# A change to a kernel

A Trainium2 kernel in Tile for eight cores. Each change is traced through the code before it is run; then its result is given, and at the end why.

## The reference

~~~python
import math
import jax, jax.numpy as jnp
from jax import lax
import numpy as np
D_MODEL = 1024
BATCH = 1
SEQ = 512
DEPTH = 1
ATTN_HEAD_DIM = 64
ATTN_Q_HEADS = 16
ATTN_KV_HEADS = 2
ATTN_GROUP = ATTN_Q_HEADS // ATTN_KV_HEADS
ATTN_WIDTH = ATTN_Q_HEADS * ATTN_HEAD_DIM
ATTN_KV_WIDTH = ATTN_KV_HEADS * ATTN_HEAD_DIM
WINDOW = 128
ATTN_BLOCK = 128
HGRN_EXPAND = 128
HGRN_HEADS = D_MODEL // HGRN_EXPAND
HGRN_K = HGRN_EXPAND
HGRN_V = D_MODEL // HGRN_HEADS
HGRN_KEY_WIDTH = HGRN_HEADS * HGRN_K
HGRN_WIDTH = HGRN_HEADS * HGRN_V
CHUNK = 64
FFN_HIDDEN = -(-(8 * D_MODEL) // (3 * 256)) * 256
EPS = 1e-6
NEG_INF = -1e30
IN_SPLITS = (ATTN_WIDTH, ATTN_KV_WIDTH, ATTN_KV_WIDTH,
             HGRN_KEY_WIDTH, HGRN_KEY_WIDTH, HGRN_WIDTH, HGRN_WIDTH,
             D_MODEL, D_MODEL)
IN_WIDTH = sum(IN_SPLITS)
kernel_name = "hybrid_swa_sink_hgrn2_gated_block"
def rmsnorm(x, g):
    xf = x.astype(jnp.float32)
    y = xf * lax.rsqrt(jnp.mean(xf * xf, axis=-1, keepdims=True) + EPS)
    return (y * g.astype(jnp.float32)).astype(x.dtype)
def split_columns(p):
    idx = np.cumsum(np.array(IN_SPLITS))[:-1].tolist()
    return jnp.split(p, idx, axis=-1)
def sliding_window_sink_attention(q, k, v, sinks):
    B, S = q.shape[0], q.shape[1]
    nb = S // ATTN_BLOCK
    qb = q.reshape(B, nb, ATTN_BLOCK, ATTN_KV_HEADS, ATTN_GROUP, ATTN_HEAD_DIM)
    kb = k.reshape(B, nb, ATTN_BLOCK, ATTN_KV_HEADS, ATTN_HEAD_DIM)
    vb = v.reshape(B, nb, ATTN_BLOCK, ATTN_KV_HEADS, ATTN_HEAD_DIM)
    def with_prev(t):
        prev = jnp.concatenate([jnp.zeros_like(t[:, :1]), t[:, :-1]], axis=1)
        return jnp.concatenate([prev, t], axis=2)
    kw, vw = with_prev(kb), with_prev(vb)
    scale = 1.0 / math.sqrt(ATTN_HEAD_DIM)
    scores = jnp.einsum('bnqhgd,bnkhd->bnhgqk', qb, kw).astype(jnp.float32) * scale
    qi = jnp.arange(ATTN_BLOCK)[:, None]
    kj = jnp.arange(2 * ATTN_BLOCK)[None, :]
    rel = qi + ATTN_BLOCK - kj
    key_pos = jnp.arange(nb)[:, None, None] * ATTN_BLOCK - ATTN_BLOCK + kj[None]
    valid = (rel >= 0)[None] & (rel < WINDOW)[None] & (key_pos >= 0)
    scores = jnp.where(valid[None, :, None, None], scores, NEG_INF)
    sink = jnp.broadcast_to(
        sinks.astype(jnp.float32).reshape(1, 1, ATTN_KV_HEADS, ATTN_GROUP, 1, 1),
        scores.shape[:-1] + (1,))
    probs = jax.nn.softmax(jnp.concatenate([scores, sink], axis=-1), axis=-1)[..., :-1]
    out = jnp.einsum('bnhgqk,bnkhd->bnqhgd', probs.astype(v.dtype), vw)
    return out.reshape(B, S, ATTN_WIDTH)
def hgrn2_chunkwise(q, k, v, log_f):
    B, S, H, K = q.shape
    V = v.shape[-1]
    n = S // CHUNK
    def to_chunks(t):
        return t.reshape(B, n, CHUNK, H, t.shape[-1]).transpose(1, 0, 3, 2, 4)
    causal = jnp.tril(jnp.ones((CHUNK, CHUNK), dtype=bool))
    def step(state, inp):
        qc, kc, vc, gc = inp
        b = jnp.cumsum(gc, axis=2)
        b_mid = b[:, :, CHUNK // 2 - 1:CHUNK // 2]
        b_last = b[:, :, -1:]
        a = jnp.einsum('bhck,bhsk->bhcs', qc * jnp.exp(b - b_mid), kc * jnp.exp(b_mid - b))
        a = jnp.where(causal, a, 0.0)
        o = (jnp.einsum('bhcs,bhsv->bhcv', a, vc)
             + jnp.einsum('bhck,bhkv->bhcv', qc * jnp.exp(b), state))
        state = (jnp.exp(b_last)[:, :, 0, :, None] * state
                 + jnp.einsum('bhsk,bhsv->bhkv', kc * jnp.exp(b_last - b), vc))
        return state, o
    s0 = jnp.zeros((B, H, K, V), jnp.float32)
    _, o = lax.scan(step, s0, (to_chunks(q), to_chunks(k), to_chunks(v), to_chunks(log_f)))
    return o.transpose(1, 0, 3, 2, 4).reshape(B, S, H, V)
def hgrn2_branch(hq, hf, hi, hg, lb, norm_g):
    B, S = hq.shape[0], hq.shape[1]
    fp = hf.astype(jnp.float32)
    log_f = jnp.log(lb + (1.0 - lb) * jax.nn.sigmoid(fp))
    k = (1.0 - lb) * jax.nn.sigmoid(-fp)
    q = jax.nn.silu(hq.astype(jnp.float32))
    shp_k = (B, S, HGRN_HEADS, HGRN_K)
    o = hgrn2_chunkwise(q.reshape(shp_k), k.reshape(shp_k),
                        hi.astype(jnp.float32).reshape(B, S, HGRN_HEADS, HGRN_V),
                        log_f.reshape(shp_k))
    o = o * lax.rsqrt(jnp.mean(o * o, axis=-1, keepdims=True) + EPS)
    o = o.reshape(B, S, HGRN_WIDTH) * norm_g.astype(jnp.float32)
    o = o * jax.nn.sigmoid(hg.astype(jnp.float32))
    return o.astype(hq.dtype)
def setup_float32(seed: int = 0) -> dict:
    key = jax.random.key(0)
    ks = jax.random.split(key, 20)
    D, F = D_MODEL, FFN_HIDDEN
    nrm = lambda k, shape, fan_in: jax.random.normal(k, shape, jnp.float32) * fan_in ** -0.5
    gain = lambda k, shape: 1.0 + 0.05 * jax.random.normal(k, shape, jnp.float32)
    return {
        "x": jax.random.normal(ks[0], (BATCH, SEQ, D), jnp.float32),
        "norm_mix_g": gain(ks[1], (DEPTH, D)),
        "w_in": nrm(ks[2], (DEPTH, D, IN_WIDTH), D),
        "b_in": 0.01 * jax.random.normal(ks[3], (DEPTH, IN_WIDTH), jnp.float32),
        "attn_sinks": 0.5 * jax.random.normal(ks[4], (DEPTH, ATTN_Q_HEADS), jnp.float32),
        "hgrn_lb_logits": gain(ks[5], (DEPTH + 1, HGRN_KEY_WIDTH)),
        "hgrn_norm_g": gain(ks[6], (DEPTH, HGRN_WIDTH)),
        "w_branch_attn": nrm(ks[7], (DEPTH, ATTN_WIDTH, D), ATTN_WIDTH),
        "w_branch_hgrn": nrm(ks[8], (DEPTH, HGRN_WIDTH, D), HGRN_WIDTH),
        "w_out": nrm(ks[9], (DEPTH, D, D), D),
        "norm_ffn_g": gain(ks[10], (DEPTH, D)),
        "w_ffn_gate": nrm(ks[11], (DEPTH, D, F), D),
        "w_ffn_up": nrm(ks[12], (DEPTH, D, F), D),
        "w_ffn_down": nrm(ks[13], (DEPTH, F, D), F),
        "norm_final_g": gain(ks[14], (D,)),
    }
def reference_float32(x, norm_mix_g, w_in, b_in, attn_sinks, hgrn_lb_logits, hgrn_norm_g,
              w_branch_attn, w_branch_hgrn, w_out, norm_ffn_g, w_ffn_gate, w_ffn_up,
              w_ffn_down, norm_final_g):
    lb_all = jnp.cumsum(jax.nn.softmax(hgrn_lb_logits.astype(jnp.float32), axis=0), axis=0)
    h = x
    for layer in range(DEPTH):
        u = rmsnorm(h, norm_mix_g[layer])
        p = jnp.einsum('bsd,de->bse', u, w_in[layer]) + b_in[layer]
        aq, ak, av, hq, hf, hi, hg, gate_a, gate_b = split_columns(p)
        y_attn = sliding_window_sink_attention(aq, ak, av, attn_sinks[layer])
        y_hgrn = hgrn2_branch(hq, hf, hi, hg, lb_all[layer], hgrn_norm_g[layer])
        ya = jnp.einsum('bse,ed->bsd', y_attn, w_branch_attn[layer])
        yb = jnp.einsum('bse,ed->bsd', y_hgrn, w_branch_hgrn[layer])
        merged = jax.nn.sigmoid(gate_a) * ya + jax.nn.sigmoid(gate_b) * yb
        h = h + jnp.einsum('bsd,de->bse', merged, w_out[layer])
        u = rmsnorm(h, norm_ffn_g[layer])
        z = (jax.nn.silu(jnp.einsum('bsd,df->bsf', u, w_ffn_gate[layer]))
             * jnp.einsum('bsd,df->bsf', u, w_ffn_up[layer]))
        h = h + jnp.einsum('bsf,fd->bsd', z, w_ffn_down[layer])
    return rmsnorm(h, norm_final_g)
_drawn_inputs = setup_float32
def setup_float32(seed=0):
    import zlib
    import numpy as np
    out = dict(_drawn_inputs(seed))
    spreads = {}
    factors = {'b_in': 5.456, 'attn_sinks': 8.0, 'hgrn_lb_logits': 8.0, 'hgrn_norm_g': 3.5}
    for name, (base, spread) in spreads.items():
        noise = np.random.default_rng([zlib.crc32(name.encode()), seed]).standard_normal(out[name].shape)
        drawn = base * np.exp(spread * noise) if base else spread * noise
        out[name] = __import__('jax').numpy.asarray(drawn.astype(out[name].dtype))
    for name, factor in factors.items():
        out[name] = (out[name] * factor).astype(out[name].dtype)
    return out
def setup_inputs():
    return {k: jnp.asarray(v).astype(jnp.bfloat16) for k, v in setup_float32(0).items()}
def reference(**inputs):
    out = reference_float32(**{k: v.astype(jnp.float32) for k, v in inputs.items()})
    return jax.tree.map(lambda v: v.astype(jnp.bfloat16), out)
~~~

## The kernel

This version passes the check below. Parts that the changes do not touch are left out, as marked.

~~~python
from concourse import mybir
import concourse.bass as bass
BF = mybir.dt.bfloat16
F32 = mybir.dt.float32
U8 = mybir.dt.uint8
ACTF = mybir.ActivationFunctionType
OP = mybir.AluOpType
AX = mybir.AxisListType
EPS = 1e-6
LNEXP = "natural_log_exp_and_others"
NEG = -1e30
def input_shard_spec():
# ... lines 13 to 22 left out
def kernel(tc, ins, outs):
    nc = tc.nc
    V, S, P, T = nc.vector, nc.scalar, nc.gpsimd, nc.tensor
    G = [list(range(8))]
    ET = mybir.EngineType
    with (
        tc.sbuf_pool(name="sb", bufs=1) as sb,
        tc.sbuf_pool(name="wk", bufs=2) as wk,
        tc.psum_pool(name="psA", bufs=6) as psA,
        tc.psum_pool(name="psB", bufs=2) as psB,
        tc.manual_schedule(engines={ET.Activation, ET.PE, ET.DVE, ET.Pool}),
    ):
        def mm_tile(name, shape=(128, 512)):
            return psA.tile(list(shape), F32, name=name, tag="mm")
        def tp_tile(name):
            return psB.tile([128, 1024], BF, name=name, tag="tp")
        pidg = nc.gpsimd.partition_id()
# ... lines 40 to 43 left out
        pid = nc.sync.partition_id()
        bin_ = ins["b_in"]
        kvo = pidg // 4 * 64
        ident = sb.tile([128, 128], BF, name="ident")
        P.memset(ident[:], 0.0)
        P.affine_select(out=ident[:], in_=ident[:], compare_op=OP.not_equal, fill=1.0, base=0,
# ... lines 50 to 52 left out
        rowF = sb.tile([1, 128], BF, name="rowF")
        S.preload_act_table_set(LNEXP)
        S.dma_start(out=rows1[:], in_=ins["norm_mix_g"][0].rearrange("(k p) -> k p", p=128))
        S.dma_start(out=rows[9:11, :], in_=ins["hgrn_lb_logits"][:, :])
        S.dma_start(out=rows[8:9, :], in_=ins["hgrn_norm_g"][:, :])
        b6 = bin_[0, 1280:7424].rearrange("(j c) -> j c", c=1024)
        P.dma_start(out=rows[0:6, :], in_=b6[:, bass.ds(pidg * 128, 128)])
        P.dma_start(out=rows[6:7, :], in_=bin_[:, bass.ds(pidg * 128, 128)])
        P.dma_start(out=rows[7:8, :].rearrange("p (a c) -> p a c", a=2),
                    in_=bin_[:, 1024:1280].rearrange("p (a c) -> p a c", a=2)[:, :, bass.ds(kvo, 64)])
        bv = sb.tile([128, 128], BF, name="bv")
        P.dma_start(out=bv[:], in_=bin_[:, bass.ds(pidg * 128 + 3328, 128)].to_broadcast([128, 128]))
        sinks = sb.tile([128, 2], BF, name="sinks")
        wi = ins["w_in"][0].rearrange("(k p) e -> p k e", p=128)
        def wslice(name, off):
            t = sb.tile([128, 8, 128], BF, name=name, tag=name)
            nc.sync.dma_start(out=t[:], in_=wi[:, :, bass.ds(pid * 128 + off, 128)])
            return t
        def colslice(name, src):
            t = sb.tile([128, 8, 128], BF, name=name)
            nc.sync.dma_start(out=t[:], in_=ins[src][0].rearrange("(k p) e -> p k e", p=128)[:, :, bass.ds(pid * 128, 128)])
# ... lines 74 to 76 left out
        nc.sync.dma_start(out=sinks[:], in_=ins["attn_sinks"][:, :].to_broadcast([128, 2]))
# ... lines 78 to 82 left out
        nc.sync.dma_start(out=rowF[:], in_=ins["norm_ffn_g"][:, :])
        w_gb = wslice("w_gb", 6400)
        w_ga = wslice("w_ga", 5376)
# ... lines 86 to 88 left out
        nc.sync.dma_start(out=xc[:], in_=ins["x"][0].rearrange("(t p) d -> p t d", p=128)[:, :, bass.ds(pid * 128, 128)])
        w_o = colslice("w_o", "w_out")
        w_g = sb.tile([128, 8, 352], BF, name="w_g")
        w_u = sb.tile([128, 8, 352], BF, name="w_u")
        w_d = sb.tile([128, 3, 1024], BF, name="w_d")
        gfin = sb.tile([128, 256], BF, name="gfin")
        nc.sync.dma_start(out=w_g[:], in_=ins["w_ffn_gate"][0].rearrange("(k p) e -> p k e", p=128))
        nc.sync.dma_start(out=w_u[:], in_=ins["w_ffn_up"][0].rearrange("(k p) e -> p k e", p=128))
        nc.sync.dma_start(out=gfin[:], in_=ins["norm_final_g"][:].rearrange("(j f) -> j f", j=4)
                          .unsqueeze(0).to_broadcast([32, 4, 256]))
        warm = sb.tile([128, 512], BF, name="warm")
        V.memset(warm[:], 0.0)
        eps = sb.tile([128, 1], F32, name="eps")
        V.memset(eps[:], EPS)
        wps = mm_tile("wps")
        for i in range(5):
            T.matmul(wps[:], lhsT=warm[:, 0:128], rhs=warm[:], start=True, stop=True)
        kz = sb.tile([128, 2, 512], BF, name="kz", tag="kz")
        V.memset(kz[:], 0.0)
        ones_m = sb.tile([128, 128], BF, name="ones_m")
# ... lines 109 to 115 stand in the diff
        P.memset(rmask[:, :, 0:1], 0.0)
        aT = sb.tile([128, 4, 128], BF, name="aT")
        P.memset(aT[:], 0.0)
        cm = sb.tile([128, 128], BF, name="cm")
        P.memset(cm[:], 1.0)
        P.affine_select(out=cm[:], in_=cm[:], compare_op=OP.is_ge, fill=0.0, base=0,
                        pattern=[[1, 128]], channel_multiplier=-1)
        P.memset(cm[0:64, 64:128], 0.0)
        cmu = sb.tile([128, 4, 128], U8, name="cmu")
        P.tensor_copy(cmu[:], cm[:].unsqueeze(1).to_broadcast([128, 4, 128]))
        amask = sb.tile([128, 2, 256], BF, name="amask")
        P.memset(amask[:], 0.0)
        P.affine_select(out=amask[:], in_=amask[:], compare_op=OP.is_ge, fill=NEG, base=-1,
                        pattern=[[0, 2], [1, 256]], channel_multiplier=-1)
        P.affine_select(out=amask[:], in_=amask[:], compare_op=OP.is_ge, fill=NEG, base=128,
                        pattern=[[0, 2], [-1, 256]], channel_multiplier=1)
        amask0 = sb.tile([128, 2, 160], BF, name="amask0")
# ... lines 133 to 143 left out
        vec1_ps = mm_tile("vec_ps")
        T.matmul(vec1_ps[:, 0:8], lhsT=rows1[:], rhs=ident[0:8, 0:8], start=True, stop=True)
        tpx = [(psB if q < 2 else psA).tile([128, 2, 512], BF, name="tpx", tag="tp" if q < 2 else "mm")
               for q in range(4)]
        def sq(eng, t):
            j = wk.tile([128, 1024], BF, name="j")
            if eng is S:
                S.activation(j[:], xt[t][:, 0:1024], ACTF.Square, accum_out=ssq[:, t:t + 1])
            else:
                V.scalar_tensor_tensor(j[:], xt[t][:, 0:1024], 1.0, xt[t][:, 0:1024], OP.mult, OP.mult,
                                       accum_out=ssq[:, t:t + 1])
        def xT(t):
            for k in KORD:
                T.transpose(tpx[k // 2][:, k % 2, 128 * t:128 * t + 128], xt[t][:, 128 * k:128 * k + 128], ident[:])
        def evac(k, eng):
            if eng is S:
                S.activation(uT[:, k, :], tpx[k // 2][:, k % 2, :], ACTF.Copy, scale=g1[:, k:k + 1])
            else:
                V.tensor_scalar(uT[:, k, :], tpx[k // 2][:, k % 2, :], g1[:, k:k + 1], None, OP.mult)
# ... lines 163 to 171 left out
        vec_ps = mm_tile("vec_ps")
        T.matmul(vec_ps[:, 0:11], lhsT=rows[:], rhs=ident[0:11, 0:11], start=True, stop=True)
# ... lines 174 to 177 left out
        S.activation(rst[:], ssq[:], ACTF.Ln, bias=eps[:], scale=1.0 / 1024)
        S.activation(rst[:], rst[:], ACTF.Exp, scale=-0.5)
        for t in range(4):
            V.tensor_scalar(dg[:, t, :], ident[:], rst[:, t:t + 1], None, OP.mult)
# ... lines 182 to 190 left out
        p_hf = mm_tile("p_hf")
        rb_ps = mm_tile("rb_ps")
        for i, k in enumerate(KHF):
            T.matmul(p_hf[:], lhsT=w_hf[:, k, :], rhs=uT[:, k, :], start=(i == 0), stop=(i == 7))
            if i == 4:
                for t in range(4):
                    T.matmul(rb_ps[:, 128 * t:128 * t + 128], lhsT=ones_m[:], rhs=dg[:, t, :], start=True, stop=True)
        S.activation(rb[:], rb_ps[:], ACTF.Copy)
        lbs = sb.tile([128, 2], F32, name="lbs")
        S.activation(rbb[:], rb_ps[:], ACTF.Copy)
        S.activation(dd[:], dd[:], ACTF.Exp, scale=-1.0)
        S.activation(dd[:], dd[:], ACTF.Ln, bias=1.0)
        S.activation(lbs[:], dd[:], ACTF.Exp, scale=-1.0)
# ... lines 204 to 206 left out
        nvec = sb.tile([128, 6], F32, name="nvec")
        V.tensor_scalar(nvec[:], vec[:, 0:6], -1.0, None, OP.mult)
        def sigmoid(out, e, src, neg_bias):
            S.activation(e, src, ACTF.Exp, bias=neg_bias, scale=-1.0)
            S.activation(e, e, ACTF.Ln, bias=1.0)
            S.activation(out, e, ACTF.Exp, scale=-1.0)
        uNt = [sb.tile([128, 1152], BF, name=f"un{q}", tag=f"x{q}") for q in range(4)]
        uN = [uNt[k // 2][:, 512 * (k % 2):512 * (k % 2) + 512] for k in range(8)]
        nomlb = sb.tile([128, 1], F32, name="nomlb")
        t_hf = sb.tile([128, 512], F32, name="t_hf", tag="b")
        V.tensor_tensor(t_hf[:], p_hf[:], rb[:], OP.mult)
        P.tensor_tensor(uN[6], uT[:, 6, :], rbb[:], OP.mult)
        P.tensor_tensor(uN[7], uT[:, 7, :], rbb[:], OP.mult)
        p_hq = mm_tile("p_hq")
        for k in range(8):
            T.matmul(p_hq[:], lhsT=w_hq[:, k, :], rhs=uT[:, k, :], start=(k == 0), stop=(k == 7))
        sig = sb.tile([128, 512], F32, name="sig", tag="sig")
        sigmoid(sig[:], t_hf[:], t_hf[:], nvec[:, 1:2])
        V.tensor_scalar(nomlb[:], omlb, -1.0, None, OP.mult)
        for k in range(4):
            V.tensor_tensor(uN[k], uT[:, k, :], rbb[:], OP.mult)
        logf = sb.tile([128, 512], F32, name="logf", tag="logf")
        S.activation(logf[:], sig[:], ACTF.Ln, bias=lb, scale=omlb)
        kk_ = sb.tile([128, 512], BF, name="kk", tag="kk")
        P.tensor_scalar(kk_[:], sig[:], nomlb[:], omlb, OP.mult, OP.add)
        t_hq = sb.tile([128, 512], F32, name="t_hq", tag="d")
        V.tensor_tensor(t_hq[:], p_hq[:], rb[:], OP.mult)
        sq_ = sb.tile([128, 512], F32, name="sq", tag="sq")
        sigmoid(sq_[:], sq_[:], t_hq[:], nvec[:, 0:1])
        V.tensor_tensor(uN[4], uT[:, 4, :], rbb[:], OP.mult)
        V.tensor_tensor(uN[5], uT[:, 5, :], rbb[:], OP.mult)
        def proj(name, w, ks=range(8), ps=None):
            if ps is None:
                ps = mm_tile(name)
            for k in ks:
                T.matmul(ps[:], lhsT=w(k), rhs=uN[k], start=(k == 0), stop=(k == 7))
            return ps
        p_vh = mm_tile("p_vh")
        for t in range(4):
            for k in range(8):
                T.matmul(p_vh[:, 128 * t:128 * t + 128], lhsT=uT[:, k, 128 * t:128 * t + 128], rhs=w_v[:, k, :],
                         start=(k == 0), stop=(k == 7))
        vh = sb.tile([128, 4, 128], BF, name="vh")
        def vh_cp(t):
            V.scalar_tensor_tensor(vh[:, t, :], p_vh[:, 128 * t:128 * t + 128], rst[:, t:t + 1], bv[:],
                                   OP.mult, OP.add)
        b = sb.tile([128, 512], F32, name="b", tag="b")
        V.tensor_tensor_scan(b[:], rmask[:].rearrange("p a c -> p (a c)"), logf[:], 0.0, OP.mult, OP.add)
        b3 = b[:].rearrange("p (c s) -> p c s", s=64)
        d = sb.tile([128, 8, 64], F32, name="dd_", tag="kz2")
        V.tensor_tensor(d[:], b3, b3[:, :, 31:32].to_broadcast([128, 8, 64]), OP.subtract)
        df = d[:].rearrange("p c s -> p (c s)")
        al = sb.tile([128, 7], F32, name="al")
        V.tensor_tensor(al[:].unsqueeze(2), d[:, 0:7, 63:64], b3[:, 1:8, 31:32], OP.add)
        E1 = sb.tile([128, 512], BF, name="E1", tag="E1")
        E2 = sb.tile([128, 512], BF, name="E2", tag="E2")
        S.activation(E2[:], df, ACTF.Exp, scale=-1.0)
        S.activation(E1[:], df, ACTF.Exp)
        S.activation(al[:], al[:], ACTF.Exp)
# ... lines 266 to 268 left out
        V.scalar_tensor_tensor(qs[:], t_hq[:], b_hq, sq_[:], OP.add, OP.mult)
        V.tensor_tensor(kt[:], kk_[:], E2[:], OP.mult)
        vh_cp(0)
        w_k = sb.tile([128, 8, 2, 64], BF, name="w_k", tag="w_k")
        P.tensor_copy(w_k[:, :, 0, :], w_kv[:, :, 0, bass.ds(kvg, 64)])
        P.tensor_copy(w_k[:, :, 1, :], w_kv[:, :, 1, bass.ds(kvg, 64)])
        for am in (amask, amask0):
            P.tensor_scalar(am[:, :, 0], sinks[:], 8.0, None, OP.mult)
        p_aq = proj("p_aq", lambda k: w_aq[:, k, :])
        wk_ = lambda k: w_k[:, k, :, :].rearrange("p a c -> p (a c)")
        w_hg_ = lambda k: w_hg[:, k, :]
        p_hg = proj("p_hg", w_hg_, range(3))
        kTt = sb.tile([128, 4, 128], BF, name="kTt")
        tp = tp_tile("tpk")
        for p in range(4):
            T.transpose(tp[:, 128 * p:128 * p + 128], kt[:, 128 * p:128 * p + 128], ident[:])
        V.tensor_copy(kTt[:].rearrange("p a c -> p (a c)"), tp[:, 0:512])
        for t in range(1, 4):
            vh_cp(t)
        V.tensor_tensor(qt[:], qs[:], E1[:], OP.mult)
        proj("p_hg", w_hg_, range(3, 8), p_hg)
        qa = sb.tile([128, 512], BF, name="qa")
        S.activation(qa[:], p_aq[:], ACTF.Identity, bias=b_aq)
# ... lines 292 to 301 stand in the diff
        yh = sb.tile([128, 512], BF, name="yh")
        t1 = sb.tile([128, 512], F32, name="t1", tag="sq")
        sga = sb.tile([128, 512], BF, name="sga")
        sgb = sb.tile([128, 512], BF, name="sgb")
        St = sb.tile([128, 7, 128], BF, name="St")
        Tc = sb.tile([128, 7, 128], F32, name="Tc")
        py, po, U, sc, pT, tpps = {}, {}, {}, {}, {}, {}
        def a_score(n):
            k0 = 32 if n == 0 else 1
            nk = 160 if n == 0 else 256
            pss = mm_tile("pss")
            s_ = pss[:, 0:2 * nk].rearrange("p (h k) -> p h k", h=2)
            am = amask0 if n == 0 else amask
            T.matmul(s_[:, :, 0:k0], lhsT=ident[:], rhs=am[:, :, 0:k0], start=True, stop=True)
            T.matmul(s_[:, :, k0:nk], lhsT=ident[:], rhs=am[:, :, k0:nk], start=True, stop=False)
            T.matmul(s_[:, :, k0:nk], lhsT=qa[:, 128 * n:128 * n + 128],
                     rhs=kz[:, :, 128 * (n + 1) - nk + k0:128 * (n + 1)], start=False, stop=True)
            sc[n] = s_
        def a_exp(n):
            nk = 160 if n == 0 else 256
            mx = wk.tile([128, 2], F32, name="mx", bufs=4)
            V.tensor_reduce(mx[:], sc[n], AX.X, OP.max)
            nm = wk.tile([128, 2], F32, name="nm", bufs=4)
            V.tensor_scalar(nm[:], mx[:], -0.125, None, OP.mult)
            for hd in range(2):
                S.activation(pp[n][:, hd, 256 - nk:256], sc[n][:, hd, :], ACTF.Exp, bias=nm[:, hd:hd + 1], scale=0.125)
        def a_tr(n, eng=None, copy=True):
            tpp = tpps[n] = tp_tile("tpp")
            for hd in range(2):
                for kb in range(2):
                    T.transpose(tpp[:, 256 * hd + 128 * kb:256 * hd + 128 * kb + 128],
                                pp[n][:, hd, 128 * kb:128 * kb + 128], ident[:])
            if copy:
                a_tc(n)
        def a_tc(n):
            pT[n] = wk.tile([128, 2, 2, 128], BF, name="pT", bufs=4)
            V.tensor_copy(pT[n][:].rearrange("p a b c -> p (a b c)"), tpps[n][:, 0:512])
        def a_pv(n):
            h, i0 = n // 2, 128 * (n % 2)
            if n % 2 == 0:
                py[h] = mm_tile("py")
            for c0, blocks in ((0, [(va[:, n, :], 1)] + ([(vp[:, n - 1, :], 0)] if n > 0 else [])),
                               (256, [(ones_m[:, 0:64], 1), (ones_m[:, 0:64], 0)])):
                for i, (w_, kb) in enumerate(blocks):
                    for hd in range(2):
                        T.matmul(py[h][64 * hd:64 * hd + 64, c0 + i0:c0 + i0 + 128], lhsT=w_, rhs=pT[n][:, hd, kb, :],
                                 start=(i == 0), stop=(i == len(blocks) - 1))
        def a_norm(h, f=None, *a):
            rl = wk.tile([128, 256], F32, name="rl")
            S.activation(rl[:], py[h][:, 256:512], ACTF.Ln)
            if f is not None:
                f(*a)
            S.activation(rl[:], rl[:], ACTF.Exp, scale=-1.0)
            V.tensor_tensor(ya_t[:, 256 * h:256 * h + 256], py[h][:, 0:256], rl[:], OP.mult)
        def v_t():
            S.activation(vT[:], p_k[64:128, :], ACTF.Identity, bias=b_k[64:128, :])
            tpv = tp_tile("tpv")
            for t in range(4):
                T.transpose(tpv[:, 64 * t:64 * t + 64], vT[:, 128 * t:128 * t + 128], ident[0:64, 0:64])
# ... lines 361 to 365 left out
        def u_mm():
            U[0], U[1] = mm_tile("U"), mm_tile("U")
            for p in range(4):
                for e in range(2):
                    T.matmul(U[e][:, 128 * p:128 * p + 128], lhsT=kTt[64 * e:64 * e + 64, p, :],
                             rhs=vh[64 * e:64 * e + 64, p, :], start=True, stop=True)
        def state(c):
# ... lines 373 to 375 left out
            else:
                V.scalar_tensor_tensor(Tc[:, c, :], Tc[:, c - 1, :], al[:, c - 1:c], uc, OP.mult, OP.add)
        def state_s(c):
            if c % 2:
                P.tensor_scalar(St[:, c, :], Tc[:, c, :], al[:, c:c + 1], None, OP.mult)
                return
            S.activation(St[:, c, :], Tc[:, c, :], ACTF.Copy, scale=al[:, c:c + 1])
        osq, lr = {}, {}
        def h_out(h):
            po[h] = mm_tile("po")
            for p in (2 * h, 2 * h + 1):
                o0 = 128 * (p % 2)
                T.matmul(po[h][:, o0:o0 + 128], lhsT=vh[:, p, :], rhs=aT[:, p, :], start=True, stop=False)
                for e in range(2):
# ... lines 390 to 392 left out
                    T.matmul(po[h][:, o0 + 64 * e:o0 + 64 * e + 64], lhsT=St[:, c - 1, :],
                             rhs=qt[:, 64 * c:64 * c + 64], start=False, stop=(e == 1))
            osq[h] = wk.tile([128, 256], BF, name="osq")
            S.activation(osq[h][:], po[h][:, 0:256], ACTF.Square)
        pms = {}
        def h_stat1m(h):
            pms[h] = psB.tile([128, 512], F32, name="pm", tag="tp")
            T.matmul(pms[h][:, 0:256], lhsT=oneD[:], rhs=osq[h][:], start=True, stop=True)
        def h_stat1a(h):
            lr[h] = wk.tile([128, 256], F32, name="lr")
            S.activation(lr[h][:], pms[h][:, 0:256], ACTF.Ln, bias=eps[:])
            S.activation(lr[h][:], lr[h][:], ACTF.Exp, scale=-0.5)
        def t1_(h):
            sl = slice(256 * h, 256 * h + 256)
            V.scalar_tensor_tensor(t1[:, sl], po[h][:, 0:256], vec[:, 8:9], lr[h][:], OP.mult, OP.mult)
        def yh_(h):
            sl = slice(256 * h, 256 * h + 256)
            P.tensor_tensor(yh[:, sl], t1[:, sl], sg[:, sl], OP.mult)
        Ya = [sb.tile([128, 8, 256], BF, name=f"Ya{h}") for h in range(2)]
        Yh = [sb.tile([128, 8, 256], BF, name=f"Yh{h}") for h in range(2)]
        Mg = [sb.tile([128, 8, n], BF, name=f"Mg{h}") for h, n in enumerate((128, 128, 128, 128))]
        Hg = [sb.tile([128, 8, n], BF, name=f"Hg{h}") for h, n in enumerate((128, 128, 128, 128))]
# ... lines 415 to 424 stand in the diff
                inc = cc.remote_dma_broadcast_einops(dst, src, remote_sem=s, **kw)
                cc.wait_inc(s, inc, acquire=[dst if sync is None else sync])
            AGP = "R p f -> S p R f"
# ... lines 428 to 433 stand in the diff
                         rhs=qt[:, 128 * p:128 * p + 128], start=True, stop=True)
            sgf = sb.tile([128, 512], F32, name="sgf", tag="b")
            S.activation(sgf[:], p_hg[:], ACTF.Exp, bias=nvec[:, 3:4], scale=-1.0)
            S.activation(sgf[:], sgf[:], ACTF.Ln, bias=1.0)
            for c in range(3):
                state(c)
                state_s(c)
            S.activation(sg[:], sgf[:], ACTF.Exp, scale=-1.0)
            V.copy_predicated(aT[:].rearrange("p a c -> p (a c)"), cmu[:].rearrange("p a c -> p (a c)"), ps_a[:])
            for c in range(3, 7):
                state(c)
                state_s(c) if c % 2 else None
            p_k = proj("p_k", wk_, range(5))
            h_out(0)
            proj("p_k", wk_, range(5, 8), p_k)
            state_s(4)
            state_s(6)
            V.tensor_scalar(kz[0:64, 0, :], p_k[0:64, :], b_k[0:64, :], None, OP.add)
# ... lines 452 to 454 left out
            p_gb = mm_tile("p_g")
            def gb(lo, hi):
                proj("p_g", w_gb_, range(lo, hi), p_gb)
# ... lines 458 to 472 left out
            bcast(Yh[0][:], yh[:, 0:256], repeat=AGP)
# ... lines 474 to 479 left out
            a_exp(3)
            a_tc(0)
            a_tc(1)
            gbf = sb.tile([128, 512], F32, name="gbf", tag="logf")
            gaf = sb.tile([128, 512], F32, name="gaf", tag="kz2")
            S.activation(gbf[:], p_gb[:], ACTF.Exp, bias=nvec[:, 5:6], scale=-1.0)
            t1_(1)
            yh_(1)
            bcast(Yh[1][:], yh[:, 256:512], repeat=AGP)
            a_tr(2)
            a_pv(0)
            a_pv(1)
            a_tr(3)
            def gbl():
                S.activation(gbf[:], gbf[:], ACTF.Ln, bias=1.0)
            a_norm(0, gbl)
# ... lines 496 to 524 stand in the diff
                ps = psB.tile([128, 512], F32, name="wps", tag="tp")
                for _ in range(n):
                    T.matmul(ps[:], lhsT=warm[:, 0:128], rhs=warm[:], start=True, stop=True)
            def branch(w, src, o, n):
                pb = mm_tile("pb")
                for r in range(8):
                    T.matmul(pb[:, 0:n], lhsT=w[:, r, :], rhs=src[:, r, o:o + n], start=(r == 0), stop=(r == 7))
                return pb
            tbs = {}
            def merge_b(i):
                lo, n = PCS[i]
                pb = branch(w_bh, Yh[lo // 256], lo % 256, n)
                t_b = tbs[i] = wk.tile([128, 256], F32, name="t_b")
                V.tensor_tensor(t_b[:, 0:n], sgb[:, lo:lo + n], pb[:, 0:n], OP.mult)
            def merge_a(i):
                lo, n = PCS[i]
                sl = slice(lo, lo + n)
                pa = branch(w_ba, Ya[lo // 256], lo % 256, n)
                t_a = wk.tile([128, 256], F32, name="t_a")
                V.tensor_tensor(t_a[:, 0:n], sga[:, sl], pa[:, 0:n], OP.mult)
                V.tensor_tensor(mT[:, sl], t_a[:, 0:n], tbs[i][:, 0:n], OP.add)
                bcast(Mg[i][:], mT[:, sl], repeat=AGP)
            hT = sb.tile([128, 512], BF, name="hT", tag="E1")
            hgT = sb.tile([128, 512], BF, name="hgT", tag="E2")
            rh = sb.tile([128, 512], F32, name="rh", tag="sig")
            hsq = sb.tile([128, 512], BF, name="hsq", tag="kk")
            def h_mm(i):
                lo, n = PCS[i]
                sl = slice(lo, lo + n)
                ph = mm_tile("ph")
                for a in range(n // 128):
                    T.matmul(ph[:, 128 * a:128 * a + 128], lhsT=xc[:, lo // 128 + a, :], rhs=ident[:],
                             start=(a == 0), stop=False, skip_group_check=True)
                for r in range(8):
                    T.matmul(ph[:, 0:n], lhsT=w_o[:, r, :], rhs=Mg[i][:, r, :], start=False, stop=(r == 7),
                             skip_group_check=True)
                V.tensor_scalar(hgT[:, sl], ph[:, 0:n], gF[:], None, OP.mult)
                bcast(Hg[i][:], hgT[:, sl], repeat=AGP)
                S.activation(hsq[:, sl], ph[:, 0:n], ACTF.Square)
                S.activation(hT[:, sl], ph[:, 0:n], ACTF.Copy)
            def h_stat():
# ... lines 566 to 625 stand in the diff
                    bcast(Rc[t][:], pay, rearrange=A2A)
            outv = outs[0][0].rearrange("(t r a) (j f) -> t (a j) r f", t=4, r=8, j=4)
            accs, fss, fos = {}, {}, {}
# ... lines 629 to 639 stand in the diff
                fs = fss[ts] = wk.tile([128, 1], F32, name="fs", bufs=4)
                S.activation(fj[0:n], accs[ts][0:n, 0:256], ACTF.Square, accum_out=fs[0:n])
            def f_out(ts):
                n = 64 * len(ts)
                acc, fs = accs[ts], fss[ts]
                ptot = psB.tile([128, 512], F32, name="ptot", tag="tp")
                T.matmul(ptot[0:n, 0:1], lhsT=bsum[0:n].rearrange("p a c -> p (a c)")[:, 0:n], rhs=fs[0:n],
                         start=True, stop=True)
                fr = wk.tile([128, 1], F32, name="fr")
                S.activation(fr[0:n], ptot[0:n, 0:1], ACTF.Ln, bias=eps[0:n, :], scale=1.0 / 1024)
                S.activation(fr[0:n], fr[0:n], ACTF.Exp, scale=-0.5)
                fo = wk.tile([128, 256], BF, name="fo", bufs=3)
                V.scalar_tensor_tensor(fo[0:n], acc[0:n, 0:256], fr[0:n], gfin[0:n], OP.mult, OP.mult)
                fos[ts] = fo
            def f_send(ts, t):
# ... lines 655 to 731 stand in the diff
~~~

## The check

Each version is built for the chip and then run in the instruction-level simulator with its race detector on. The run must end, and the outputs must be finite and agree with the reference within bounds. A version can fail by a data race, a semaphore race, a deadlock, NaN or inf, wrong values, a read of memory that it has not written, or a refusal by the build. The simulator fills memory that was never written with NaN and refuses most reads of bytes that still belong to an earlier tile. Tile gives a tile its slot at its first write; tiles of one tag take their slots in the order in which the code first writes them, while other ready work may be reordered; a deadlock over slots is found when the kernel is built. The race detector takes semaphore waits and drains, with what follows from them, as order. Queue order serves between TensorE's matmuls and transposes, except in the row-tile case below; on another engine it does not order a compute instruction's write after an earlier compute instruction's read, whatever the distance. It also counts as data races, when nothing orders them, two engines on one PSUM bank and 32-partition quadrant, reads included; two matmuls from different row tiles of one tiling mode into one bank and quadrant; and two Pool instructions in which different Q7 cores both read or both write the same 16 partitions, the cores being counted from each operand's start partition. A wait on an engine's compute instruction covers its earlier compute instructions. Most reads of SBUF or PSUM bytes last written under another tensor's name are refused, padding included.

## Change 1, to the kernel above

~~~diff
--- before.py
+++ after.py
@@ -109,7 +109,19 @@
         V.memset(ones_m[:], 1.0)
         oneD = sb.tile([128, 128], BF, name="oneD")
         V.memset(oneD[:], 1.0 / 128)
-        pidv = nc.vector.partition_id()
+        selj = sb.tile([128, 4, 16, 4], BF, name="selj")
+        bsum = sb.tile([128, 32, 4], F32, name="bsum")
+        idf = sb.tile([128, 16], F32, name="idf")
+        i4 = sb.tile([128, 32], F32, name="i4")
+        selh = sb.tile([128, 2, 16, 4], BF, name="selh")
+        V.tensor_reduce(idf[:], ident[:].rearrange("p (r a) -> p a r", a=16), AX.X, OP.add)
+        V.tensor_reduce(i4[:], ident[:].rearrange("p (a j) -> p a j", j=4), AX.X, OP.add)
+        V.memset(selj[:], 0.0)
+        for j in range(4):
+            V.tensor_copy(selj[:, j, :, j:j + 1], idf[:].unsqueeze(2))
+        V.tensor_copy(bsum[:], i4[:].unsqueeze(2).to_broadcast([128, 32, 4]))
+        for q in range(2):
+            V.tensor_copy(selh[:, q], ident[:].rearrange("p (j q a) -> p q a j", q=2, a=16)[:, q])
         kvg = pidg // 4 * 64
         rmask = sb.tile([128, 8, 64], F32, name="rmask")
         P.memset(rmask[:], 1.0)
@@ -292,10 +304,6 @@
         va = sb.tile([128, 4, 64], BF, name="va")
         vp = sb.tile([128, 3, 64], BF, name="vp")
         vT = sb.tile([64, 512], BF, name="vT")
-        selj = sb.tile([128, 4, 16, 4], BF, name="selj")
-        bsum = sb.tile([128, 32, 4], F32, name="bsum")
-        idf = sb.tile([128, 16], F32, name="idf")
-        i4 = sb.tile([128, 32], F32, name="i4")
         sg = sb.tile([128, 512], BF, name="sg")
         gF = sb.tile([128, 1], F32, name="gF")
         ya_t = sb.tile([128, 512], BF, name="ya_t")
@@ -415,10 +423,11 @@
         Sg = sb.tile([128, 512], BF, name="Sg")
         Rc = [sb.tile([128, 1024], BF, name=f"Rc{t}") for t in range(3)]
         Rc3 = [sb.tile([128, n], BF, name=f"Rc3{i}") for i, n in enumerate((512, 512))]
+        Rh = sb.tile([128, 512], BF, name="Rh")
         Fo = [sb.tile([128, 8, 256], BF, name=f"Fo{t}") for t in range(2)]
         P.memset(Sg[:], 0.0)
-        shared = [y[:] for y in (*Ya, *Yh, *Mg, *Hg, Sg, *Rc, *Rc3, *Fo)]
-        with tc.collective(replica_groups=G, shared_outs=shared, sems=22) as cc:
+        shared = [y[:] for y in (*Ya, *Yh, *Mg, *Hg, Sg, Rh, *Rc, *Rc3, *Fo)]
+        with tc.collective(replica_groups=G, shared_outs=shared, sems=23) as cc:
             si = iter(cc.sems)
             def bcast(dst, src, sync=None, **kw):
                 s = next(si)
@@ -428,6 +437,9 @@
             w_gb_ = lambda k: w_gb[:, k, :]
             w_ga_ = lambda k: w_ga[:, k, :]
             u_mm()
+            gF_ps = tp_tile("gF_ps")[:, 0:2]
+            T.transpose(gF_ps[:, 0:1], rowF[:], ident[0:1, 0:1])
+            V.tensor_copy(gF[:], gF_ps[:, 0:1])
             ps_a = mm_tile("ps_a")
             for p in range(4):
                 T.matmul(ps_a[:, 128 * p:128 * p + 128], lhsT=kt[:, 128 * p:128 * p + 128],
@@ -496,29 +508,20 @@
             bcast(Ya[0][:], ya_t[:, 0:256], repeat=AGP)
             S.activation(sgb[:], gbf[:], ACTF.Exp, scale=-1.0)
             a_pv(2)
-            p_ga = mm_tile("p_g")
+            p_ga = [mm_tile("p_g") for h in range(2)]
             def ga(h, lo, hi):
                 for k in range(lo, hi):
-                    T.matmul(p_ga[:, 256 * h:256 * h + 256], lhsT=w_ga[:, k, :], rhs=uN[k][:, 256 * h:256 * h + 256],
+                    T.matmul(p_ga[h][:, 0:256], lhsT=w_ga[:, k, :], rhs=uN[k][:, 256 * h:256 * h + 256],
                              start=(k == 0), stop=(k == 7))
             ga(0, 0, 4)
             a_pv(3)
             a_norm(1)
             bcast(Ya[1][:], ya_t[:, 256:512], repeat=AGP)
             ga(0, 4, 8)
-            ga(1, 0, 8)
-            gF_ps = tp_tile("gF_ps")[:, 0:2]
-            T.transpose(gF_ps[:, 0:1], rowF[:], ident[0:1, 0:1])
-            V.tensor_copy(gF[:], gF_ps[:, 0:1])
-            V.tensor_reduce(idf[:], ident[:].rearrange("p (r a) -> p a r", a=16), AX.X, OP.add)
-            V.tensor_reduce(i4[:], ident[:].rearrange("p (a j) -> p a j", j=4), AX.X, OP.add)
-            V.memset(selj[:], 0.0)
-            for j in range(4):
-                V.tensor_copy(selj[:, j, :, j:j + 1], idf[:].unsqueeze(2))
-            V.tensor_copy(bsum[:], i4[:].unsqueeze(2).to_broadcast([128, 32, 4]))
-            for h in range(2):
+            def sga_(h):
                 sl = slice(256 * h, 256 * h + 256)
-                sigmoid(sga[:, sl], gaf[:, sl], p_ga[:, sl], nvec[:, 4:5])
+                sigmoid(sga[:, sl], gaf[:, sl], p_ga[h][:, 0:256], nvec[:, 4:5])
+            sga_(0)
             mT = sb.tile([128, 512], BF, name="mT", tag="qs")
             PCS = ((0, 128), (128, 128), (256, 128), (384, 128))
             def keep_warm(n):
@@ -566,60 +569,77 @@
                 pst = psB.tile([128, 512], F32, name="pst", tag="tp")
                 T.matmul(pst[:], lhsT=ones_m[:], rhs=hsq[:], start=True, stop=True)
                 srow = sb.tile([1, 512], BF, name="srow")
-                V.tensor_copy(srow[:, 0:256], pst[0:1, 0:256])
-                V.tensor_copy(srow[:, 256:512], pst[0:1, 256:512])
+                S.activation(srow[:], pst[0:1, :], ACTF.Copy)
                 bcast(Sg[0:8, :], srow[:], repeat="R p f -> S (R p) f", sync=Sg[:])
             zT = sb.tile([128, 3, 512], BF, name="zT", tag="w_kv")
             MS = (128, 128, 96)
-            def ffn_mm(i, m):
-                n = PCS[i][1]
-                pgu = mm_tile("pgu")
-                for e, w in enumerate((w_g, w_u)):
-                    for r in range(8):
-                        T.matmul(pgu[0:MS[m], n * e:n * e + n], lhsT=w[:, r, 128 * m:128 * m + MS[m]], rhs=Hg[i][:, r, :],
-                                 start=(r == 0), stop=(r == 7))
-                return pgu
+            def gu(key, m, pieces=None):
+                pieces = pieces or (key,)
+                n = 128 * len(pieces)
+                ps = pgu[key, m] = mm_tile("pgu")
+                for q, i in enumerate(pieces):
+                    for e, w in enumerate((w_g, w_u)):
+                        c0 = n * e + 128 * q
+                        for r in range(8):
+                            T.matmul(ps[0:MS[m], c0:c0 + 128], lhsT=w[:, r, 128 * m:128 * m + MS[m]], rhs=Hg[i][:, r, :],
+                                     start=(r == 0), stop=(r == 7))
             def rstd_h():
                 pr_ = psB.tile([128, 512], F32, name="pr", tag="tp")
                 T.matmul(pr_[:], lhsT=ones_m[:], rhs=Sg[:], start=True, stop=True)
                 S.activation(rh[:], pr_[:], ACTF.Ln, bias=eps[:], scale=1.0 / 1024)
                 S.activation(rh[:], rh[:], ACTF.Exp, scale=-0.5)
             ab_tags = iter(("d", "logf", "b", "kz", "w_k", "kz2") * 2)
-            def ffn_scale(i, m, pgu):
-                lo, n = PCS[i]
+            SPAN = {0: (0, 256), 2: (256, 128), 3: (384, 128)}
+            pgu, abt, prt, et, st_ = {}, {}, {}, {}, {}
+            def ff_sc(key, m):
+                lo, n = SPAN[key]
                 pm_ = MS[m]
-                tag = next(ab_tags)
-                ab = sb.tile([128, 2, 256], F32, name="ab", tag=tag)
-                V.tensor_tensor(ab[0:pm_, :, 0:n], pgu[0:pm_, 0:2 * n].rearrange("p (e c) -> p e c", e=2),
+                ab = abt[key, m] = sb.tile([128, 2, 256], F32, name="ab", tag=next(ab_tags))
+                V.tensor_tensor(ab[0:pm_, :, 0:n], pgu[key, m][0:pm_, 0:2 * n].rearrange("p (e c) -> p e c", e=2),
                                 rh[0:pm_, lo:lo + n].unsqueeze(1).to_broadcast([pm_, 2, n]), OP.mult)
-                return ab
-            def ffn_act(i, m, ab):
-                lo, n = PCS[i]
-                pm_ = MS[m]
-                s1_ = wk.tile([128, 256], BF, name="s1_", bufs=3)
-                S.activation(s1_[0:pm_, 0:n], ab[0:pm_, 0, 0:n], ACTF.Silu)
-                V.tensor_tensor(zT[0:pm_, m, lo:lo + n], s1_[0:pm_, 0:n], ab[0:pm_, 1, 0:n], OP.mult)
+            def ff_pr(key, m):
+                n, pm_ = SPAN[key][1], MS[m]
+                pr = prt[key, m] = wk.tile([128, 256], F32, name="pr_", bufs=3)
+                ab = abt[key, m]
+                V.tensor_tensor(pr[0:pm_, 0:n], ab[0:pm_, 0, 0:n], ab[0:pm_, 1, 0:n], OP.mult)
+            def ff_e(key, m):
+                n, pm_ = SPAN[key][1], MS[m]
+                e = et[key, m] = wk.tile([128, 256], F32, name="e_", bufs=3)
+                S.activation(e[0:pm_, 0:n], abt[key, m][0:pm_, 0, 0:n], ACTF.Exp, scale=-1.0)
+            def ff_l(key, m):
+                n, pm_ = SPAN[key][1], MS[m]
+                e = et[key, m]
+                S.activation(e[0:pm_, 0:n], e[0:pm_, 0:n], ACTF.Ln, bias=1.0)
+            def ff_s(key, m):
+                n, pm_ = SPAN[key][1], MS[m]
+                e = et[key, m]
+                S.activation(e[0:pm_, 0:n], e[0:pm_, 0:n], ACTF.Exp, scale=-1.0)
+            def ff_z(key, m):
+                (lo, n), pm_ = SPAN[key], MS[m]
+                V.tensor_tensor(zT[0:pm_, m, lo:lo + n], et[key, m][0:pm_, 0:n], prt[key, m][0:pm_, 0:n], OP.mult)
             pays = [sb.tile([128, 1152], BF, name="pay", tag=f"x{t}")[:, 0:1024] for t in range(4)]
-            def pay_zero():
-                for t in range(4):
-                    V.memset(pays[t], 0.0)
+            hx = sb.tile([128, 4, 128], BF, name="hx")
             def hxt(h):
                 tph = tp_tile("tph")
                 for i in range(2):
                     T.transpose(tph[:, 128 * i:128 * i + 128], hT[:, 256 * h + 128 * i:256 * h + 128 * i + 128], ident[:])
-                for i in range(2):
-                    V.tensor_copy(pays[2 * h + i][:, bass.ds(pidv * 128, 128)], tph[:, 128 * i:128 * i + 128])
+                V.tensor_copy(hx[:, 2 * h:2 * h + 2, :].rearrange("p a c -> p (a c)"), tph[:, 0:256])
             A2A = "R (S a) f -> S (R a) f"
-            def down(t, i, split=1):
+            def cp(eng, dst, src):
+                if eng is S:
+                    S.activation(dst, src, ACTF.Copy)
+                else:
+                    V.tensor_copy(dst, src)
+            def down(t, i, engs=(V,)):
                 pay = pays[t]
-                n = 512 // split
-                for c in range(split):
+                n = 512 // len(engs)
+                for c, eng in enumerate(engs):
                     ps = mm_tile("pd")
                     lo = 512 * i + n * c
                     for m in range(3):
                         T.matmul(ps[:, 0:n], lhsT=zT[0:MS[m], m, 128 * t:128 * t + 128],
                                  rhs=w_d[0:MS[m], m, lo:lo + n], start=(m == 0), stop=(m == 2))
-                    V.tensor_tensor(pay[:, lo:lo + n], ps[:, 0:n], pay[:, lo:lo + n], OP.add)
+                    cp(eng, pay[:, lo:lo + n], ps[:, 0:n])
                 if t == 3:
                     bcast(Rc3[i][:], pay[:, 512 * i:512 * i + 512], rearrange=A2A)
                 elif i == 1:
@@ -629,11 +649,16 @@
             def f_acc(ts, js=(0, 1, 2, 3)):
                 if js[0] == 0:
                     accs[ts] = mm_tile("acc")
+                    for i, t in enumerate(ts):
+                        for q in range(2):
+                            T.matmul(accs[ts][64 * i:64 * i + 64, 128 * q:128 * q + 128],
+                                     lhsT=selh[:, q].rearrange("p a j -> p (a j)"), rhs=Rh[:, 128 * t:128 * t + 128],
+                                     start=True, stop=False, skip_group_check=True)
                 for j in js:
                     for i, t in enumerate(ts):
                         src = Rc[t][:, 256 * j:256 * j + 256] if t < 3 else Rc3[j // 2][:, 256 * (j % 2):256 * (j % 2) + 256]
                         T.matmul(accs[ts][64 * i:64 * i + 64, 0:256], lhsT=selj[:, j].rearrange("p a j -> p (a j)"),
-                                 rhs=src, start=(j == 0), stop=(j == 3))
+                                 rhs=src, start=False, stop=(j == 3), skip_group_check=True)
             def f_sq(ts):
                 n = 64 * len(ts)
                 fj = wk.tile([128, 256], BF, name="fj")
@@ -655,77 +680,85 @@
                 F, p0 = Fo[t // 2], 64 * (t % 2)
                 q0 = 64 * ts.index(t)
                 bcast(F[p0:p0 + 64], fos[ts][q0:q0 + 64], repeat=AGP)
-                nc.sync.dma_start(out=outv[t], in_=F[p0:p0 + 64])
-            for i in (0, 2):
-                merge_b(i)
-                merge_b(i + 1)
-                merge_a(i)
-                merge_a(i + 1)
-            for i in range(4):
-                h_mm(i)
-            pgu, abt = {}, {}
-            pgu[0, 0] = ffn_mm(0, 0)
+            def f_store(eng, t):
+                eng.dma_start(out=outv[t], in_=Fo[t // 2][64 * (t % 2):64 * (t % 2) + 64])
+            merge_b(0)
+            merge_b(1)
+            ga(1, 0, 8)
+            sga_(1)
+            merge_a(0)
+            merge_a(1)
+            merge_b(2)
+            merge_a(2)
+            h_mm(0)
+            merge_b(3)
+            merge_a(3)
+            h_mm(1)
+            h_mm(2)
+            gu(0, 0, (0, 1))
+            h_mm(3)
+            gu(0, 1, (0, 1))
             h_stat()
-            pay_zero()
-            pgu[0, 1] = ffn_mm(0, 1)
-            pgu[0, 2] = ffn_mm(0, 2)
-            rstd_h()
+            gu(0, 2, (0, 1))
             S.dma_start(out=w_d[:, 0:2, :], in_=ins["w_ffn_down"][0][0:256, :].rearrange("(m p) d -> p m d", p=128))
             S.dma_start(out=w_d[0:96, 2, :], in_=ins["w_ffn_down"][0][256:352, :])
-            for m in range(3):
-                abt[0, m] = ffn_scale(0, m, pgu[0, m])
-            for m in range(3):
-                pgu[1, m] = ffn_mm(1, m)
-                abt[1, m] = ffn_scale(1, m, pgu[1, m])
-            S.preload_act_table(ACTF.Silu)
             hxt(0)
             hxt(1)
-            def gu(i, m):
-                pgu[i, m] = ffn_mm(i, m)
-            def sc_(i, m):
-                abt[i, m] = ffn_scale(i, m, pgu[i, m])
-            def act(*ms):
-                for i, m in ms:
-                    ffn_act(i, m, abt[i, m])
-            gu(2, 0)
-            act((0, 0), (0, 1), (0, 2))
-            sc_(2, 0)
-            gu(2, 1)
-            act((1, 0), (1, 1))
-            sc_(2, 1)
-            gu(2, 2)
-            act((1, 2), (2, 0))
-            sc_(2, 2)
+            bcast(Rh[:], hx[:].rearrange("p a c -> p (a c)"), rearrange=A2A)
+            rstd_h()
+            M3 = range(3)
+            for m in M3:
+                ff_sc(0, m)
+                ff_e(0, m)
+            for m in M3:
+                ff_pr(0, m)
+                ff_l(0, m)
+            for m in M3:
+                gu(2, m)
+            for m in M3:
+                ff_s(0, m)
+                ff_z(0, m)
+                ff_sc(2, m)
+                ff_e(2, m)
+            for m in M3:
+                ff_pr(2, m)
+                ff_l(2, m)
+            for m in M3:
+                ff_s(2, m)
             down(0, 0)
-            act((2, 1), (2, 2))
             down(0, 1)
-            gu(3, 0)
-            sc_(3, 0)
-            act((3, 0),)
+            for m in M3:
+                ff_z(2, m)
             down(1, 0)
             down(1, 1)
-            gu(3, 1)
-            sc_(3, 1)
-            act((3, 1),)
-            gu(3, 2)
-            sc_(3, 2)
-            act((3, 2),)
-            S.preload_act_table_set(LNEXP)
-            down(2, 0)
+            for m in M3:
+                gu(3, m)
+            for m in M3:
+                ff_sc(3, m)
+                ff_e(3, m)
+                ff_l(3, m)
+                ff_s(3, m)
+                ff_pr(3, m)
+                ff_z(3, m)
             f_acc((0, 1))
             f_sq((0, 1))
-            down(2, 1)
-            down(3, 0)
-            down(3, 1, 2)
+            down(2, 0)
             f_out((0, 1))
             f_send((0, 1), 0)
             f_send((0, 1), 1)
+            down(2, 1)
+            down(3, 0, (S,))
+            down(3, 1, (V, S))
+            f_store(S, 0)
+            f_store(S, 1)
             f_acc((2,))
             f_sq((2,))
             f_out((2,))
             f_send((2,), 2)
+            f_store(nc.sync, 2)
             f_acc((3,), (0, 1))
             f_acc((3,), (2, 3))
             f_sq((3,))
             f_out((3,))
             f_send((3,), 3)
+            f_store(nc.sync, 3)
~~~

### Trace

1. The diff, hunk by hunk.
 - H1: drops `pidv`; moves `selj`, `bsum`, `idf`, `i4` and their VectorE fills up, beside `ones_m`; adds `selh` [128,2,16,4].
 - H2: drops the old declarations.
 - H3: adds `Rh` [128,512], puts it in `shared`, sems 22 to 23.
 - H4: moves the `gF_ps` transpose (tag "tp") to just after `u_mm()`.
 - H5: `p_ga` becomes two "mm" tiles; `sga_(h)` replaces the loop.
 - H6: `srow` copied by ScalarE; `gu` packs two pieces into one bank; Silu becomes Exp/Ln/Exp with new tags `pr_`, `e_`; `hx` replaces the add into `pays`; `down` copies instead of adding.
 - H7: `f_acc` seeds the bank from `Rh` through `selh`; the `selj` matmuls lose their start.
 - H8: new order of calls; output stores in `f_store`.

2. H1 values. `idf[p,a]` sums ident columns r*16+a over r, so it is 1 where p%16 == a. `selj[:, j, :, j:j+1]` puts that at j. All four slices are covered by `V.memset(selj[:], 0.0)` first. `selh[:, q]` takes ident column 32j+16q+a, so it is 1 where p = 32j+16q+a. Both q are written, 64 elements each, so the tile is full before any read. Sources are `ident` (Pool) only, written earlier. The `bsum`, `i4` lines are unchanged text. The old `pidv` was used only in `hxt`, which no longer names it.

3. H3 semaphore count. `next(si)` per bcast: Yh 2, Ya 2, Mg 4, Hg 4, Sg 1, Rh 1, Rc 3, Rc3 2, F 4, which is 23. It matches `sems=23`.

4. H4. Does `gF` exist in time? It stays in the kept declarations before the collective. `rowF` is loaded by the sync queue early. The transpose writes one bf16 column, and `V.tensor_copy(gF[:], gF_ps[:, 0:1])` reads only that column. Only one "tp" slot is held, until that copy. It closes there.

5. H5. Is the order of `sga` right? `sga_(0)` fills columns 0:256 before `merge_a(0)` and `merge_a(1)` (0:128, 128:256). `ga(1, 0, 8)` and `sga_(1)` come before `merge_a(2)` (256:384) and `merge_a(3)`. `p_ga[1]` takes its slot at its first write, after the `pb` tiles of `merge_b(0)` and `merge_b(1)`, whose VectorE reads precede. `uN[k]` is still live: its x{q} slots go to `pays`, first written in `down`, later than `ga(1, 0, 8)`.

6. H6, `gu`. For key 0, n = 256, c0 runs 0, 256, 128, 384: four disjoint 128-column groups filling one 2 KiB bank. Each group has start at r=0 and ends at r=7 before the next begins, so a later start clears bits of finished groups only, and data stays. `ff_sc` reads `[e, 0:256]`, which matches. For keys 2 and 3, n = 128 and columns 0:256 are read.

7. Slots for those. Six "mm" slots: three for key 0, released by `ff_sc(0, m)`; `gu(2, m)` takes three more. `ff_sc(0, m)` needs `rh`, from `rstd_h`, which stands before in PE order and needs only the Sg broadcast sent in `h_stat`. "tp": pst, tph, tph, pr; each third waits for a ScalarE or VectorE read already issued. No cycle.

8. Tags `e_` and `pr_`, three buffers. `ff_e(2, 0)` needs the buffer of (0,0), last read in `ff_z(0, 0)`, which stands before it in the same loop trip. `ff_e(3, 0)` follows `ff_z(2, m)`. `ff_pr(2, 0)` follows all `ff_z(0, m)`. The `ab_tags` draw nine of twelve: (2,2) takes "kz2" after `gaf`'s last use in `sga_(1)`; (3,0) takes "d" after `ff_pr(0, 0)`. Algebra: exp(-ln(1+exp(-a))) is sigmoid(a), times a*b, which is silu(a)*b.

9. `pays` no longer zeroed. `cp` covers columns 0:512 and 512:1024 in full; for t=3, i=1 with `(V, S)` n = 256 twice. Bcast sources lie within 0:1024. Nothing unwritten is sent.

10. `Rh` layout. `hx[:, t, f]` holds token 128t+p, feature 128*pid+f. After "R (S a) f -> S (R a) f", core S has at partition 16R+a, column 128t+f, token 128t+16S+a, feature 128R+f. `f_acc` needs row 4a+j, column c: feature 256j+c. With q = c//128, R = 2j+q, partition 32j+16q+a, exactly `selh[:, q]`. The index map is right.

11. H7, how the seed and the sums combine in the bank. First trip of `f_acc((0, 1))`, i=0, t=0:
 - q=0: output `accs[0:64, 0:128]`, `start=True, stop=False`.
 - q=1: output `accs[0:64, 128:256]`, `start=True` again.
 - then j=0: output `[0:64, 0:256]`, `start=False`, and j=1, 2, 3 likewise.
 Does the second start leave the first seed able to accumulate? The Trainium skill's PSUM page states that a start matmul clears the written bits of the whole 2 KiB bank on every quadrant its output touches, not only its own columns. Columns 0:128 and 128:256 are 512 B each of one bank, and both outputs are on quadrants 0 and 1.

12. Running the bits. After q=0: bits on columns 0:128 set, data = residual. After q=1: all bits of the bank on quadrants 0 and 1 cleared, then 128:256 set; the data at 0:128 remains but its bits are clear. At j=0 with start False: columns 128:256 add onto the residual; columns 0:128 overwrite it. j=1..3 then add on both halves. So `acc[:, 0:128]` lacks the residual h. The same happens for i=1 on quadrants 2 and 3 (64:128), untouched by i=0, and again for `(2,)` and `(3,)`.

13. Is it caught or masked? `skip_group_check=True` is on these matmuls, so a group check need not refuse them. `h_mm` differs: there `start=(a == 0)` starts only once. No other path adds the residual now, since `pays` hold the down product alone. The loss is fixed by PE program order, with no schedule dependence, and finite.

14. Size of the effect. For each 256-wide block, features 256j to 256j+127 lose h, whose x part has unit variance. `f_sq` sums squares over the damaged columns, so `fr` shifts the other half too. Half of the outputs are far from the reference.

15. Remaining places. `f_store` reads `Fo` after the bcast of `f_send` with its acquire wait; ScalarE and sync may both issue DMAs. `f_acc((0, 1))` before `down(2, 0)` on PE waits only on Rc[0], Rc[1] and Rh, all sent before it in code by every core. For `(3,)`, `js[0] == 0` seeds once and the second call adds only. `S.activation(srow[:], pst[0:1, :], ACTF.Copy)` is a legal PSUM read with an SBUF output.

16. Weighing: no race, slot cycle, unwritten read or refusal emerged. The one finding is certain on every schedule: the second `start=True` in the seed loop discards the q=0 residual when j=0 arrives. The forecast is a run that ends with finite outputs that disagree with the reference.

Verdict before the run: it gives wrong values (chance of passing: 10 in 100).

### Result

The version gave wrong values.

~~~text
AssertionError: relative error 6.980007e-01 > 2e-2
assert 0.698000702316632 < 0.02
~~~

## Trying a fix

Steps 11 and 12 of the trace found this fault. The message's relative error, 6.980007e-01 against 2e-2, fits the residual missing from half the columns. The second seed needs `start=False`, so that only q=0 clears the bank's written bits.

~~~diff
--- before.py
+++ after.py
@@ -654,5 +654,5 @@
                             T.matmul(accs[ts][64 * i:64 * i + 64, 128 * q:128 * q + 128],
                                      lhsT=selh[:, q].rearrange("p a j -> p (a j)"), rhs=Rh[:, 128 * t:128 * t + 128],
-                                     start=True, stop=False, skip_group_check=True)
+                                     start=(q == 0), stop=False, skip_group_check=True)
                 for j in js:
                     for i, t in enumerate(ts):
~~~

The q=0 start clears the bank's bits on its two quadrants; q=1 then finds clear bits at columns 128:256, overwrites old data and leaves the bits of 0:128 set. All `selj` products add onto the seeds. For i=1 the start touches only the other two quadrants. `h_mm` already writes its seed's flag in this form, `start=(a == 0)`, though with its 128-column pieces it issues only one seed each. No slot or semaphore count changes. A second numeric fault in the regrouped FFN or the `Rh` layout could have been hidden, but the index maps check out. Chance of passing: 94 in 100.

The patched version passed the check.

The run confirms that with the one start flag changed the outputs agree; it was the only hunk, so it was tested alone. The patched version was not run on a chip. The patch cures the fault: the `Rh` seed of both halves now stays in the sum. It adds no order and gives up no overlap and no part of the change. No other printed place needs the same mend.

## Why change 1 failed

The deciding rule is from the Trainium skill's PSUM page: a start matmul clears the written bits, not the data, of its whole 2 KiB bank on every 32-partition quadrant its output touches.

In the passing kernel a single start at j=0 covered all 256 columns, and the residual was added in SBUF. The page reports the clearing as measured on trn2, with no error raised, so a chip would lose the same terms.

The trace in hindsight. Steps 11 and 12 decided it, and step 13 correctly rules out another path for the residual. Recounted and right: 23 semaphores, 512 B per half, quadrants 0 and 1 for i=0 and 2 and 3 for i=1, the `selh` index map, four 128-column groups in each `gu` bank of key 0 (two for keys 2 and 3), nine of twelve tags.

Step 2's claim that `pidv` served only `hxt` rests partly on left-out lines; that the version built and ran settles it. The patched version differs from the failing one only in the start flag, so its pass also settles the doubts of steps 7, 8, 10 and 15 on slots, tags, the `Rh` layout and the stores, as far as the simulator goes.

To carry over. When a change leaves several column pieces of one PSUM bank and quadrant, seeds or open groups alike, still waiting for unstarted matmuls to add to them, count the starts: only the first matmul issued there may carry one, because a later start makes the next unstarted matmul overwrite the earlier pieces. A start after a piece has had all its matmuls leaves that piece's data intact, as in `gu`.
